# A change to a kernel

A Trainium2 kernel in raw Bass for eight cores. Each change is traced through the code before it is run; then its result is given, and at the end why.

## The inputs

From the reference program:

~~~python
D_MODEL = 1024
BATCH = 8
SEQ = 2048
DEPTH = 1
PLE_DIM = 256
POOL_WIDTH = D_MODEL // 2
POOL_GROUPS = 4
POOL_GROUP_DIM = POOL_WIDTH // POOL_GROUPS
POOL_WINDOWS = (2, 4, 8, 16)
SB_HEAD_DIM = 64
SB_HEADS = (D_MODEL // 2) // SB_HEAD_DIM
SB_WIDTH = SB_HEADS * SB_HEAD_DIM
Q_BLOCK = 128
N_BRANCHES = 2
OFF_Q = POOL_WIDTH
OFF_K = OFF_Q + SB_WIDTH
OFF_V = OFF_K + SB_WIDTH
OFF_GATE = OFF_V + SB_WIDTH
IN_WIDTH = OFF_GATE + N_BRANCHES * D_MODEL
N_GROUPS = 4
EXPERTS_PER_GROUP = 8
TOP_K_IN_GROUP = 2
D_EXPERT = D_MODEL // 2
LN_EPS = 1e-5
DEEPNORM_ALPHA = (2.0 * DEPTH) ** 0.25
DEEPNORM_BETA = (8.0 * DEPTH) ** -0.25
def setup_inputs(seed: int = 0) -> dict:
    key = jax.random.key(seed)
    ks = jax.random.split(key, 24)
    L, D = DEPTH, D_MODEL
    def nrm(k, shape, scale):
        return jax.random.normal(k, shape, jnp.float32) * scale
    col_scale = jnp.concatenate([
        jnp.ones((POOL_WIDTH + 2 * SB_WIDTH,), jnp.float32),
        jnp.full((SB_WIDTH,), DEEPNORM_BETA, jnp.float32),
        jnp.ones((N_BRANCHES * D,), jnp.float32)])
    return {
        "x": nrm(ks[0], (BATCH, SEQ, D), 1.0),
        "p": nrm(ks[1], (DEPTH, BATCH, SEQ, PLE_DIM), 1.0),
        "w_in": nrm(ks[2], (L, D, IN_WIDTH), D ** -0.5) * col_scale,
        "w_pool": nrm(ks[3], (L, POOL_GROUPS, POOL_GROUP_DIM, POOL_GROUP_DIM), POOL_GROUP_DIM ** -0.5),
        "pool_scale": 1.0 + nrm(ks[4], (L, POOL_WIDTH), 0.1),
        "w_pu": nrm(ks[5], (L, POOL_WIDTH, D), DEEPNORM_BETA * POOL_WIDTH ** -0.5),
        "w_au": nrm(ks[6], (L, SB_WIDTH, D), DEEPNORM_BETA * SB_WIDTH ** -0.5),
        "w_o": nrm(ks[7], (L, D, D), DEEPNORM_BETA * D ** -0.5),
        "ln1_g": 1.0 + nrm(ks[8], (L, D), 0.02),
        "ln1_b": nrm(ks[9], (L, D), 0.02),
        "w_rg": nrm(ks[10], (L, D, N_GROUPS), D ** -0.5),
        "b_rg": nrm(ks[11], (L, N_GROUPS), 0.01),
        "w_re": nrm(ks[12], (L, N_GROUPS, D, EXPERTS_PER_GROUP), D ** -0.5),
        "b_re": nrm(ks[13], (L, N_GROUPS, EXPERTS_PER_GROUP), 0.01),
        "w_eg": nrm(ks[14], (L, N_GROUPS, EXPERTS_PER_GROUP, D, D_EXPERT), DEEPNORM_BETA * D ** -0.5),
        "w_eu": nrm(ks[15], (L, N_GROUPS, EXPERTS_PER_GROUP, D, D_EXPERT), DEEPNORM_BETA * D ** -0.5),
        "w_ed": nrm(ks[16], (L, N_GROUPS, EXPERTS_PER_GROUP, D_EXPERT, D), DEEPNORM_BETA * D_EXPERT ** -0.5),
        "w_pg": nrm(ks[17], (L, D, D), D ** -0.5),
        "w_pp": nrm(ks[18], (L, PLE_DIM, D), DEEPNORM_BETA * PLE_DIM ** -0.5),
        "ln2_g": 1.0 + nrm(ks[19], (L, D), 0.02),
        "ln2_b": nrm(ks[20], (L, D), 0.02),
    }
~~~

## The kernel

This version passes the check below. Parts that the changes do not touch are left out, as marked.

~~~python
import numpy as np
from contextlib import ExitStack
import concourse.bass as bass
import concourse.mybir as mybir
from concourse.bass_utils import run_bass_kernel_spmd
F32 = mybir.dt.float32
BF16 = mybir.dt.bfloat16
AF = mybir.ActivationFunctionType
ALU = mybir.AluOpType
AX = mybir.AxisListType
S = 2048
D = 1024
NT = S // 128
ALPHA = 2.0 ** 0.25
EPS = 1e-5
NEXP = 32
WIN = (2, 4, 8, 16)
ARENA_KB = 207
CB = 144
HB = CB // 2
CO = 128
NTHR = -(-(S - CB) // CO)
NOV = max(min(n * NTHR, (2 * S - n * (CB - CO + 1)) // CO) for n in range(1, NEXP + 1))
NROW = NEXP * CB + NOV * CO
NSEQ = NEXP + NOV
assert NOV == NEXP - 1
U32 = mybir.dt.uint32
I32 = mybir.dt.int32
T_ONE = 12 + NTHR
T_K = T_ONE + 32
T_E = T_K + 32
T_J = T_E + 32
T_P = T_J + NOV
NTAB = T_P + 1
ZCOL = NROW * D // 128
ZCUT = [(a, min(4096, ZCOL - a)) for a in range(0, ZCOL, 4096)]
assert ZCOL % 1024 == 0
NZ = len(ZCUT) + -(-2 * NOV // 8)
def build():
    nc = bass.Bass("TRN2", target_bir_lowering=False)
    def din(name, shape):
        return nc.dram_tensor(name, list(shape), F32, kind="ExternalInput").ap()
# ... lines 43 to 64 left out
    xs_dram = nc.dram_tensor("xsorted", [NROW, D], BF16).ap()
    ys_dram = nc.dram_tensor("ysorted", [NROW, D], F32).ap()
    acc_dram = nc.dram_tensor("accum", [S, D], F32).ap()
    out_d = nc.dram_tensor("out", [S, D], F32, kind="ExternalOutput").ap()
    with ExitStack() as es:
        arena = es.enter_context(nc.sbuf_tensor("arena", [128, ARENA_KB * 256], F32))
        ps = es.enter_context(nc.psum_tensor("ps", [128, 4096], F32))
        def sem(name):
            return es.enter_context(nc.semaphore(name))
        def R(kb, nkb, dt=F32):
            a = arena[:, int(kb * 256):int((kb + nkb) * 256)]
            return a if dt == F32 else a.bitcast(dt)
        def bank(b, n=1):
            return ps[:, b * 512:(b + n) * 512]
        def k3(ap, k):
            return ap.rearrange("p (k n) -> p k n", k=k)
# ... lines 81 to 91 left out
        XT = k3(R(14, 32, BF16), 8)
        xs = [R(62, 4), R(66, 4)]
        PO = k3(R(46, 16, BF16), 4)
        AO = k3(R(62, 16, BF16), 4)
        QT = k3(R(78, 16, BF16), 4)
# ... lines 97 to 113 left out
        tabs = R(12.25, 0.75)[:, 0:NTAB]
        idbf = R(13, 0.25, BF16)
        zt = R(176, 2, BF16)
        MG = k3(R(78, 32, BF16), 8)
# ... lines 118 to 128 left out
        x1bs = [R(62 + 4 * j, 4) for j in range(3)]
        LOG = k3(R(74, 2.25), NT)
        wr_sb = k3(R(76.5, 1.125), 8)
        tb2 = [R(186, 2), R(188, 2)]
        bnst = [R(13.25, 0.0625)[:, 0:12], R(13.3125, 0.0625)[:, 0:12]]
        STT = k3(R(206, 0.5), NT)
        x1Tfs = [k3(R(190, 4), 8), k3(R(194, 4), 8)]
        XTt = [k3(R(198, 2, BF16), 8), k3(R(200, 2, BF16), 8)]
        sgb = [R(202, 2), R(204, 2)]
        RA, RB = R(46, 2), R(48, 2)
        MA, MB, MC = R(52, 1, BF16), R(53, 1, BF16), R(54, 1, BF16)
        RD, RE_ = R(55, 2), R(57, 2)
        RS = R(59, 3)
        w1g, w2g = R(206.5, 0.0625), R(206.5625, 0.0625)
        idx1, idx2 = R(206.625, 0.0625, U32), R(206.6875, 0.0625, U32)
        widx, oidx = R(206.75, 0.125, U32), R(206.875, 0.125, U32)
        def expert_slot(kb):
            return k3(R(kb, 8, BF16), 8), k3(R(kb + 8, 8, BF16), 8), k3(R(kb + 16, 8, BF16), 4)
        w_b = [expert_slot(110 + 24 * j) for j in range(3)]
        w_o = [expert_slot(78), expert_slot(14)]
        xt_b = [k3(R(46 + 4 * j, 4, BF16)[0:HB, :], 2) for j in range(3)]
        xt_o = [R(58, 2, BF16), R(60, 2, BF16)]
        XTs = [k3(R(62, 2.25, BF16), 8), k3(R(65, 2, BF16), 8)]
        hT = [k3(R(68, 1.125, BF16), 4), k3(R(69.5, 1, BF16), 4)]
        sgx = [[R(71 + 1.125 * d2, kb) for d2 in range(2)] for kb in (1.125, 1)]
        y_b = [k3(R(182 + 8 * j, 8)[0:HB, :], 2) for j in range(2)]
        y_o = [R(198 + 4 * j, 4) for j in range(2)]
        dg = [[R((38 if i < 8 else 102) + i % 8 + 0.5 * q, 0.5) for q in range(2)] for i in range(NT)]
        def xtp(rows):
            return [ps[:, j * 512:(j + 1) * 512].bitcast(BF16)[:, 0:4 * rows].rearrange("p (k n) -> p k n", k=4) for j in range(2)]
        accb = [R(158 + 4 * i, 4) if i < 6 else R(110 + 4 * (i - 6), 4) for i in range(NT)]
        ya = [R(14 + 4 * j, 4) for j in range(6)]
        yb = [R(78 + 4 * j, 4) for j in range(6)]
        ob = [R(46 + 4 * j, 4) for j in range(4)]
        bnst2 = [R(13.25, 0.0625)[:, 0:12], R(13.3125, 0.0625)[:, 0:12]]
        STT2 = k3(R(62, 0.5), NT)
        d_ident = sem("d_ident")
        d_cst = sem("d_cst")
        d_misc = sem("d_misc")
        d_xs = [sem("d_xs0"), sem("d_xs1")]
        s_cbf = sem("s_cbf")
        s_xtp = sem("s_xtp")
        s_xta = sem("s_xta")
# ... lines 172 to 208 left out
        d_xr = [sem("d_xr0"), sem("d_xr1")]
        d_acc = [sem("d_acc0"), sem("d_acc1"), sem("d_acc2")]
        s_y = sem("s_y")
        s_r = sem("s_r")
# ... lines 213 to 241 left out
        d_wd = [sem("d_wd%d" % j) for j in range(3)]
        d_xb = [sem("d_xb%d" % j) for j in range(3)]
        d_xo = [sem("d_xo%d" % j) for j in range(2)]
        d_og = [sem("d_og%d" % j) for j in range(2)]
        d_ou = [sem("d_ou%d" % j) for j in range(2)]
        d_od = [sem("d_od%d" % j) for j in range(2)]
        d_yb = [sem("d_yb%d" % j) for j in range(2)]
        d_yo = [sem("d_yo%d" % j) for j in range(2)]
        s_dg = sem("s_dg")
        s_tr = sem("s_tr")
        s_xta2 = sem("s_xta2")
        s_xtd2 = sem("s_xtd2")
        s_g = sem("s_g")
        s_u = sem("s_u")
        s_sg = sem("s_sg")
        s_h = sem("s_h")
# ... lines 258 to 275 left out
        EV = []
        ca = cd = turn = 0
        for n in range(80):
            if n < 32 and n % 8 >= 4:
                ca += 1
            elif n < 48:
                turn += 1
                if turn % 2:
                    cd += 1
                else:
                    ca += 1
            else:
                ca += 1
                cd += 1
            EV.append((ca, cd))
        NSTEP = [0, 1, 3, 6, 10]
        UN = [(h, hf, kb) for h in range(8) for hf in range(2) for kb in range(8 * hf + 7, -1, -1)]
        NU = len(UN)
        C0 = [max(kb * 128 - hf * 1024, 0) for (h, hf, kb) in UN]
        DIAG = [kb * 128 >= hf * 1024 for (h, hf, kb) in UN]
        FIRST = [kb == 8 * hf + 7 for (h, hf, kb) in UN]
        FILL = [c0 % 512 != 0 for c0 in C0]
# ... lines 298 to 301 left out
        def pieces(c0):
            return [(c0, 512), (512, 1024)] if c0 < 512 else [(c0, 1024)]
        def base(s):
            return s % 2 == 0
        def rows_of(s):
            return CB if base(s) else CO
        def chunks_of(s):
            return [(0, HB), (HB, CB)] if base(s) else [(0, CO)]
        nY = [s // 2 * 3 + s % 2 * 2 for s in range(NSEQ + 1)]
        nDN = [2 * n for n in nY]
        GATES = [(pair, cc, tc) for pair in range(2) for cc in range(4) for tc in range(4)]
        @block.sync
        def _(sp):
# ... lines 315 to 326 left out
            def win_block(dst, cb):
                return sp.dma_start(out=dst, in_=win_d[:, cb * 512:(cb + 1) * 512].rearrange("(k p) n -> p k n", p=128))
# ... lines 329 to 334 left out
            sp.wait_ge(s_zt, 1)
            zrows = xs_dram.rearrange("r d -> (r d)").rearrange("(p n) -> p n", p=128)
            for (a, w) in ZCUT:
                sp.dma_start(out=zrows[:, a:a + w].rearrange("p (r n) -> p r n", n=1024), in_=zt[:, 0:1024].unsqueeze(1).to_broadcast([128, w // 1024, 1024])).then_inc(d_z, 16)
            orows = ys_dram[NEXP * CB:NROW, :].rearrange("(p r) (h n) -> p (r h) n", p=128, h=2)
            for a in range(0, 2 * NOV, 8):
                w = min(8, 2 * NOV - a)
                sp.dma_start(out=orows[:, a:a + w, :], in_=zt.bitcast(F32).unsqueeze(1).to_broadcast([128, w, 512])).then_inc(d_z, 16)
            sp.dma_start(out=tabs, in_=tab_d).then_inc(d_tab, 16)
            sp.wait_ge(s_gp, len(GATES))
            sp.dma_start(out=wr_sb, in_=wr_d.rearrange("(k p) n -> p k n", p=128)).then_inc(d_wr, 16)
            for i in range(NT + 2):
                if i < NT:
                    if i >= 2:
                        sp.wait_ge(s_r, i - 1)
                    sp.dma_start(out=xr[i % 2], in_=x_d[i * 128:(i + 1) * 128, :]).then_inc(d_xr[i % 2], 16)
                if i >= 2:
                    t = i - 2
                    sp.wait_ge(s_acc, 2 * t + 2)
                    sp.dma_start(out=acc_dram[t * 128:(t + 1) * 128, :], in_=x1bs[t % 3]).then_inc(d_acc[t % 3], 16)
            sp.wait_ge(s_x1, NT)
            sp.dma_start(out=g_bc, in_=ln2g_d.partition_broadcast(128)).then_inc(d_ln2, 16)
            sp.dma_start(out=b_bc, in_=ln2b_d.partition_broadcast(128)).then_inc(d_ln2, 16)
            def load_rows(e):
                sp.dma_start(out=xt_b[e % 3], in_=xs_dram[e * CB:(e + 1) * CB, :].rearrange("(p q) n -> p q n", q=2)).then_inc(d_xb[e % 3], 16)
            sp.wait_ge(s_idx, 2)
            sp.wait_ge(d_sc, 16 * 2 * NT)
            for t in range(3):
                sp.wait_ge(d_acc[t], 16 * ((NT - t + 2) // 3))
            for e in range(3):
                load_rows(e)
            for e in range(NEXP):
                if e + 3 < NEXP:
                    sp.wait_ge(s_tr, 2 * e + 1)
                    load_rows(e + 3)
                sp.wait_ge(s_ya, nY[2 * e + 1])
                sp.wait_ge(s_yd, nY[2 * e + 1])
                sp.dma_start(out=ys_dram[e * CB:(e + 1) * CB, :].rearrange("(p q) n -> p q n", q=2), in_=y_b[e % 2]).then_inc(d_yb[e % 2], 16)
                if e >= NEXP - 3:
                    g = e - (NEXP - 3)
                    sp.wait_ge(s_dn, nDN[2 * e + 1])
                    for i in range(6 * g, min(6 * g + 6, NT)):
                        sp.dma_start(out=accb[i], in_=acc_dram[i * 128:(i + 1) * 128, :]).then_inc(d_al[g], 16)
            for i in range(NT):
                sp.wait_ge(n_b, i + 1)
                sp.dma_start(out=out_d[i * 128:(i + 1) * 128, :], in_=ob[i % 4]).then_inc(d_out[i % 4], 16)
            for j in range(4):
                sp.wait_ge(d_out[j], 16 * (NT // 4))
        @block.tensor
        def _(pe):
            pe.wait_ge(d_ident, 16)
            for i in range(NT):
                b = i % 2
                pe.wait_ge(d_xs[b], 16 * (i // 2 + 1))
                if i >= 2:
                    pe.wait_ge(s_xta, i - 1)
                    pe.wait_ge(s_xtd, i - 1)
                for k in range(8):
                    ins = pe.transpose(out=ps[:, b * 1024 + k * 128: b * 1024 + (k + 1) * 128], in_=xs[b][:, k * 128:(k + 1) * 128], identity=ident)
                ins.then_inc(s_xtp, 1)
            def free_bank(n):
                if n >= 8:
                    if EV[n - 8][0]:
                        pe.wait_ge(s_eva, EV[n - 8][0])
                    pe.wait_ge(s_evd, EV[n - 8][1])
            def proj(n, w, m, tc):
                free_bank(n)
                for k in range(8):
                    ins = pe.matmul(bank(n % 8), lhsT=w[:, k, m * 128:(m + 1) * 128], rhs=XT[:, k, tc * 512:(tc + 1) * 512], start=(k == 0), stop=(k == 7))
                ins.then_inc(s_grp, 1)
# ... lines 405 to 433 left out
            def scores(u):
                h, hf, kb = UN[u]
                if u >= 2:
                    pe.wait_ge(s_e, u - 1)
                for (a, b) in pieces(C0[u]):
                    ins = pe.matmul(Zb[u % 2][:, a:b], lhsT=NKTp[:, h, kb * 128:(kb + 1) * 128], rhs=QT[:, h // 2, hf * 1024 + a: hf * 1024 + b], start=True, stop=True)
                ins.then_inc(s_z, 1)
            def sums(u):
                h, hf, kb = UN[u]
                sp_u = SPb[u % 2]
                if DIAG[u]:
                    pe.wait_ge(s_spm, nDIAG[u + 1])
                else:
                    pe.wait_ge(s_sp, u + 1)
                if u >= 1:
# ... lines 449 to 457 left out
            def mix(u):
                h, hf, kb = UN[u]
                if DIAG[u]:
                    pe.wait_ge(s_am, nDIAG[u + 1])
                    if nFILL[u + 1]:
                        pe.wait_ge(s_a0, nFILL[u + 1])
                else:
                    pe.wait_ge(s_a, u + 1)
                if FIRST[u] and nFIRST[u]:
                    pe.wait_ge(s_ao, nFIRST[u])
                for j in range(C0[u] // 512, 2):
# ... lines 469 to 497 left out
            def out_proj(i):
                if i >= 1:
                    pe.wait_ge(s_r, i)
                for hh in range(2):
                    for k in range(8):
                        ins = pe.matmul(bank(hh), lhsT=MG[:, k, i * 128:(i + 1) * 128], rhs=wo_bf[:, k, hh * 512:(hh + 1) * 512], start=(k == 0), stop=(k == 7))
                ins.then_inc(s_y, 1)
            def flip(i):
                pe.wait_ge(s_x1, i + 1)
                if i >= 1:
                    pe.wait_ge(s_ta, 2 * i)
                    pe.wait_ge(s_td, 2 * i)
                for k in range(8):
                    ins = pe.transpose(out=ps[:, 1024 + k * 128: 1024 + (k + 1) * 128], in_=x1bs[i % 3][:, k * 128:(k + 1) * 128], identity=ident)
                ins.then_inc(s_t1, 1)
            def heads(i):
# ... lines 514 to 527 left out
                        pe.wait_ge(s_log, i + 1)
                    for k in range(8):
                        ins = pe.matmul(bank(4 + hh), lhsT=XTt[b][:, k, :], rhs=wpg_bf[:, k, hh * 512:(hh + 1) * 512], start=(k == 0), stop=(k == 7))
                    ins.then_inc(s_pg, 1)
                    if i >= 1:
                        pe.wait_ge(s_tb, 2 * i - hh)
                    for k in range(2):
                        ins = pe.matmul(bank(6 + hh), lhsT=pT[:, k, i * 128:(i + 1) * 128], rhs=wpp_bf[:, k, hh * 512:(hh + 1) * 512], start=(k == 0), stop=(k == 1))
                    ins.then_inc(s_pp, 1)
            for it in range(NT + 2):
                if it < NT:
                    out_proj(it)
                if it >= 2:
                    heads(it - 2)
                if 1 <= it <= NT:
                    flip(it - 1)
            pe.wait_ge(s_mask, 1)
            pe.matmul(bank(0), lhsT=mask01, rhs=MA, start=True, stop=False)
            pe.matmul(bank(0)[:, 32:512], lhsT=ones_bf, rhs=MB[:, 0:480], start=False, stop=True)
            pe.matmul(bank(1)[:, 0:32], lhsT=ones_bf, rhs=MB[:, 480:512], start=True, stop=True).then_inc(s_rank, 1)
            def rows_T(s):
                n = s // 2
                if base(s):
                    pe.wait_ge(d_xb[n % 3], 16 * (n // 3 + 1))
                else:
                    pe.wait_ge(d_xo[n % 2], 16 * (n // 2 + 1))
                if s >= 1:
                    pe.wait_ge(s_xta2, s)
                    pe.wait_ge(s_xtd2, s)
                tp = xtp(rows_of(s))
                for k in range(8):
                    for q, (a, b) in enumerate(chunks_of(s)):
                        rows = xt_b[n % 3][:, q, :] if base(s) else xt_o[n % 2]
                        ins = pe.transpose(out=tp[k // 4][:, k % 4, a:b], in_=rows[:, k * 128:(k + 1) * 128], identity=idbf[0:b - a, 0:b - a])
                ins.then_inc(s_tr, 1)
            def gate_up(s):
                n, rows = s // 2, rows_of(s)
                pe.wait_ge(s_xta2, s + 1)
                pe.wait_ge(s_xtd2, s + 1)
                wg, wu, wd = w_b[n % 3] if base(s) else w_o[n % 2]
                for d2 in range(2):
                    if base(s):
                        pe.wait_ge(d_wg[n % 3], 16 * (n // 3 + 1))
                    else:
                        pe.wait_ge(d_og[n % 2], 16 * (n // 2 + 1))
                    if s >= 1:
                        pe.wait_ge(s_sg, 2 * s + d2 - 1)
                    for c in range(2):
                        for k in range(8):
                            ins = pe.matmul(bank(2 + d2)[:, c * rows:(c + 1) * rows], lhsT=wg[:, k, (2 * d2 + c) * 128:(2 * d2 + c + 1) * 128], rhs=XTs[s % 2][:, k, :], start=(k == 0), stop=(k == 7))
                    ins.then_inc(s_g, 1)
                    if base(s):
                        pe.wait_ge(d_wu[n % 3], 16 * (n // 3 + 1))
                    else:
                        pe.wait_ge(d_ou[n % 2], 16 * (n // 2 + 1))
                    if s >= 1:
                        pe.wait_ge(s_h, 2 * s + d2 - 1)
                    for c in range(2):
                        for k in range(8):
                            ins = pe.matmul(bank(4 + d2)[:, c * rows:(c + 1) * rows], lhsT=wu[:, k, (2 * d2 + c) * 128:(2 * d2 + c + 1) * 128], rhs=XTs[s % 2][:, k, :], start=(k == 0), stop=(k == 7))
                    ins.then_inc(s_u, 1)
            def down(s):
                n = s // 2
                pe.wait_ge(s_h, 2 * s + 2)
                if base(s):
                    pe.wait_ge(d_wd[n % 3], 16 * (n // 3 + 1))
                else:
                    pe.wait_ge(d_od[n % 2], 16 * (n // 2 + 1))
                wd = (w_b[n % 3] if base(s) else w_o[n % 2])[2]
                for m, (a, b) in enumerate(chunks_of(s)):
                    for hh in range(2):
                        if nY[s] + m:
                            pe.wait_ge(s_yd if hh else s_ya, nY[s] + m)
                        for dc in range(4):
                            ins = pe.matmul(bank(6 + hh)[0:b - a, :], lhsT=hT[s % 2][:, dc, a:b], rhs=wd[:, dc, hh * 512:(hh + 1) * 512], start=(dc == 0), stop=(dc == 3))
                        ins.then_inc(s_dn, 1)
            pe.wait_ge(s_idx, 1)
            rows_T(0)
            for s in range(NSEQ + 1):
                if s + 1 < NSEQ:
                    rows_T(s + 1)
                if s < NSEQ:
                    gate_up(s)
                if s >= 1:
                    down(s - 1)
            pe.wait_ge(s_dg, 2 * NT)
            for i in range(NT):
                b = i % 6
                pe.wait_ge(d_al[i // 6], 16 * min(6, NT - i // 6 * 6))
                if i == 0:
                    pe.wait_ge(s_ya, nY[NSEQ])
                    pe.wait_ge(s_yd, nY[NSEQ])
                if i >= 4:
                    pe.wait_ge(n_nrm, i - 3)
                pe.wait_ge(d_ga[b], 16 * (i // 6 + 1))
                pe.wait_ge(d_gb[b], 16 * (i // 6 + 1))
                for hh in range(2):
                    to = bank(i % 4 * 2 + hh)
                    half = slice(hh * 512, (hh + 1) * 512)
                    pe.matmul(to, lhsT=ident, rhs=accb[i][:, half], start=True, stop=False)
                    pe.matmul(to, lhsT=dg[i][0], rhs=ya[b][:, half], start=False, stop=False)
# ... lines 629 to 631 left out
        def _(act):
            for i in range(NT):
                act.wait_ge(s_xtp, i + 1)
                act.copy(out=XT[:, 0:4, i * 128:(i + 1) * 128], in_=k3(bank(2 * (i % 2)), 4)).then_inc(s_xta, 1)
            act.wait_ge(d_misc, 64)
            turn = 0
            for g in range(4):
                for tc in range(4):
                    turn += 1
                    if turn % 2 == 0:
                        act.wait_ge(s_grp, 8 * g + tc + 1)
                        if g:
                            act.wait_ge(s_pooled, g)
                            act.wait_ge(s_edge, NSTEP[g])
                        act.copy(out=up[:, tc * 512:(tc + 1) * 512], in_=bank((8 * g + tc) % 8)).then_inc(s_eva, 1)
                for tc in range(4):
                    n = 8 * g + 4 + tc
                    act.wait_ge(s_grp, n + 1)
                    act.activation(out=PO[:, g, tc * 512:(tc + 1) * 512], in_=bank(n % 8), func=AF.Identity, scale=pscale[:, g:g + 1]).then_inc(s_eva, 1)
            for n in range(32, 48):
                turn += 1
                if turn % 2 == 0:
                    m, tc = (n - 32) // 4, n % 4
                    act.wait_ge(s_grp, n + 1)
                    act.copy(out=QT[:, m, tc * 512:(tc + 1) * 512], in_=bank(n % 8)).then_inc(s_eva, 1)
            act.wait_ge(s_zk, 1)
            for n in range(48, 64):
# ... lines 659 to 662 left out
            for i in range(NT):
                n = 64 + i
                act.wait_ge(s_grp, n + 1)
                act.copy(out=Vp[:, i, :, 0, 0:64], in_=bank(n % 8).rearrange("p (m r d) -> p m r d", m=4, r=2)[:, :, 0, :]).then_inc(s_eva, 1)
            def soft(u):
                c0 = C0[u]
                zb = u % 2
                act.wait_ge(s_z, u + 1)
                act.activation(out=Eb[zb][:, c0:], in_=Zb[zb][:, c0:], func=AF.Exp, scale=-1.0).then_inc(s_e, 1)
                if u >= 2:
                    act.wait_ge(s_pb, u - 1)
                    act.wait_ge(s_s, nADD[u - 1])
                act.wait_ge(s_e, u + 1)
                act.activation(out=SPb[zb][:, c0:], in_=Eb[zb][:, c0:], func=AF.Ln, bias=1.0).then_inc(s_sp, 1)
            def weights(u):
                c0 = C0[u]
                zb = u % 2
                act.wait_ge(s_pb, u + 1)
                if u >= 2:
                    act.wait_ge(s_o, u - 1)
                act.activation(out=Ab[zb][:, c0:], in_=PBp[:, c0:], func=AF.Exp, scale=-1.0).then_inc(s_a, 1)
# ... lines 684 to 696 left out
            for it in range(NT + 2):
                if 1 <= it <= NT:
                    i = it - 1
                    act.wait_ge(s_x1, i + 1)
                    act.copy(out=X1B[:, i, :], in_=x1bs[i % 3]).then_inc(s_xb, 1)
                if it < NT:
                    i = it
                    st = STT[:, i, :]
                    act.wait_ge(s_nb, i + 1)
                    if i >= 3:
                        act.wait_ge(d_acc[i % 3], 16 * (i // 3))
                    act.activation(out=x1bs[i % 3], in_=rbufs[i % 2], func=AF.Identity, scale=st[:, 2:3], bias=st[:, 3:4]).then_inc(s_nrm, 1)
                if it >= 2:
                    i = it - 2
                    for hh in (1, 0):
                        act.wait_ge(s_pg, 2 * i + 2 - hh)
                        if i >= 1:
                            act.wait_ge(s_tb, 2 * i - hh)
                        act.activation(out=sgb[hh], in_=bank(4 + hh), func=AF.Sigmoid).then_inc(s_sgb, 1)
                if 1 <= it <= NT:
                    i = it - 1
                    act.wait_ge(s_t1, i + 1)
                    if i >= 2:
                        act.wait_ge(s_pg, 2 * (i - 1))
                    act.copy(out=XTt[i % 2][:, 0:4, :], in_=k3(bank(2), 4)).then_inc(s_ta, 1)
                    act.wait_ge(s_td, 2 * i + 1)
                    act.copy(out=XTt[i % 2][:, 4:8, :], in_=k3(bank(3), 4)).then_inc(s_ta, 1)
            act.wait_ge(s_ex, 1)
            act.activation(out=RS[:, 64:128], in_=RS[:, 64:128], func=AF.Exp).then_inc(s_exa, 1)
            act.wait_ge(s_ex, 2)
            act.activation(out=RS[:, 32:48], in_=RS[:, 32:48], func=AF.Exp).then_inc(s_exa, 1)
            def rows_a(s):
                act.wait_ge(s_tr, s + 1)
                if s >= 2:
                    act.wait_ge(s_u, 2 * (s - 1))
                act.copy(out=XTs[s % 2][:, 0:4, :], in_=xtp(rows_of(s))[0]).then_inc(s_xta2, 1)
            def silu(s):
                for d2 in range(2):
                    act.wait_ge(s_g, 2 * s + d2 + 1)
                    if s >= 1:
                        act.wait_ge(s_h, 2 * s + d2 - 1)
                    act.activation(out=sgx[s % 2][d2], in_=bank(2 + d2)[:, 0:2 * rows_of(s)], func=AF.Silu).then_inc(s_sg, 1)
            def out_a(s):
                n = s // 2
                if n >= 2:
                    act.wait_ge((d_yb if base(s) else d_yo)[n % 2], 16 * (n // 2))
                for m, (a, b) in enumerate(chunks_of(s)):
                    act.wait_ge(s_dn, nDN[s] + 2 * m + 1)
                    act.copy(out=y_b[n % 2][:, m, 0:512] if base(s) else y_o[n % 2][:, 0:512], in_=bank(6)[0:b - a, :]).then_inc(s_ya, 1)
            rows_a(0)
            for s in range(NSEQ + 1):
                if s + 1 < NSEQ:
                    rows_a(s + 1)
                if s < NSEQ:
                    silu(s)
                if s >= 1:
                    out_a(s - 1)
            for it in range(NT + 1):
                if it < NT:
                    st = STT2[:, it, :]
                    act.wait_ge(n_mv, it + 1)
                    act.activation(out=st[:, 4:5], in_=st[:, 1:2], func=AF.Sqrt, bias=EPS).then_inc(n_sd, 1)
                if it >= 1:
                    i = it - 1
                    st = STT2[:, i, :]
                    act.wait_ge(n_nb, i + 1)
                    if i >= 4:
                        act.wait_ge(d_out[i % 4], 16 * (i // 4))
                    act.activation(out=ob[i % 4], in_=ps[:, i % 4 * 1024:i % 4 * 1024 + 1024], func=AF.Identity, scale=st[:, 2:3], bias=st[:, 3:4]).then_inc(n_nrm, 1)
        @block.vector
        def _(dve):
            for i in range(NT):
                dve.wait_ge(s_xtp, i + 1)
# ... lines 770 to 819 left out
            for u in range(NU):
                h, hf, kb = UN[u]
                c0 = C0[u]
                if kb > 0:
                    if FIRST[u]:
                        dve.wait_ge(s_s0, nFIRST[u + 1])
                    else:
                        dve.wait_ge(s_s, nADD[u])
                    if DIAG[u]:
                        dve.wait_ge(s_spm, nDIAG[u + 1])
                    else:
                        dve.wait_ge(s_sp, u + 1)
                    dve.wait_ge(s_pb, u + 1)
                    dve.tensor_tensor(out=Sb[:, c0:], in0=Sb[:, c0:], in1=SPb[u % 2][:, c0:], op=ALU.add).then_inc(s_s, 1)
                else:
                    pb = (h % 2) * 64
                    dve.wait_ge(s_o, u + 1)
# ... lines 837 to 849 left out
                def then(ins):
                    nonlocal n
                    n += 1
                    ins.then_inc(rstd, 1)
                    dve.wait_ge(rstd, n)
# ... lines 855 to 904 left out
            T = NT
            nq = [0]
            def chain(ins):
                ins.then_inc(s_q, 1)
                nq[0] += 1
                dve.wait_ge(s_q, nq[0])
            def bc(a2, n):
                return a2.unsqueeze(2).to_broadcast([128, T, n])
            def tabrow(o, n, t=T):
                return tabs[:, o:o + n].unsqueeze(1).to_broadcast([128, t, n])
# ... lines 915 to 919 left out
            def first_of(mask, n, o):
                chain(dve.tensor_tensor(out=mask, in0=mask, in1=tabrow(o, n), op=ALU.mult))
                chain(dve.reduce_max(out=gm, in_=mask, axis=AX.X))
                chain(dve.tensor_tensor(out=mask, in0=mask, in1=bc(gm, n), op=ALU.is_equal))
            def four(ap):
                return ap.rearrange("p (t g e) -> p t g e", t=T, g=4)
            def by_group(m8):
                return m8.unsqueeze(2).to_broadcast([128, T, 4, 8])
# ... lines 928 to 948 left out
            for sh in (1, 2, 4, 8):
                w = 32 * sh
                dve.tensor_copy(out=dst[:, 0:w], in_=src[:, 0:w])
                chain(dve.tensor_tensor(out=dst[:, w:512], in0=src[:, w:512], in1=src[:, 0:512 - w], op=ALU.add))
                src, dst = dst, (MC if dst is MB else MB)
            chain(dve.tensor_copy(out=MB, in_=MC))
            dve.tensor_copy(out=MA[:, 0:2], in_=MA[:, 0:2]).then_inc(s_mask, 1)
# ... lines 956 to 971 left out
            chain(dve.tensor_tensor(out=df, in0=ovi, in1=ov, op=ALU.subtract))
            chain(dve.scalar_tensor_tensor(out=df, in0=df, scalar=float(CO), in1=tabs[:, T_K:T_K + 32], op0=ALU.mult, op1=ALU.add))
            rk = bank(0)
            chain(dve.scalar_tensor_tensor(out=RB.rearrange("p (t e) -> p t e", t=T), in0=rk.rearrange("p (t e) -> p t e", t=T), scalar=float(CB),
                                           in1=df.unsqueeze(1).to_broadcast([128, T, 32]), op0=ALU.is_ge, op1=ALU.mult))
            chain(dve.tensor_tensor(out=RB, in0=RB, in1=rk, op=ALU.add))
            chain(dve.tensor_tensor(out=RB.rearrange("p (t e) -> p t e", t=T), in0=RB.rearrange("p (t e) -> p t e", t=T), in1=tabrow(T_E, 32), op=ALU.add))
            chain(dve.tensor_tensor(out=four(RA), in0=four(RB), in1=gm4, op=ALU.mult))
            chain(dve.tensor_tensor(out=four(RD), in0=four(RA), in1=by_group(mk1), op=ALU.mult))
            chain(dve.reduce_sum(out=gm, in_=RD.rearrange("p (t e) -> p t e", t=T), axis=AX.X))
            chain(dve.tensor_tensor(out=four(RE_), in0=four(RA), in1=by_group(mk2), op=ALU.mult))
            chain(dve.reduce_sum(out=m1, in_=RE_.rearrange("p (t e) -> p t e", t=T), axis=AX.X))
            chain(dve.tensor_copy(out=idx1, in_=gm))
            chain(dve.tensor_copy(out=idx2, in_=m1))
            dve.tensor_copy(out=RS[:, 0:1], in_=RS[:, 0:1]).then_inc(s_idx, 1)
            half = (NOV + 1) // 2
            for a in range(0, NOV, half):
                n = min(half, NOV - a)
                c3 = RA[:, 0:n * 32].rearrange("p (j e) -> p j e", e=32)
                chain(dve.tensor_tensor(out=c3, in0=ovi.unsqueeze(1).to_broadcast([128, n, 32]), in1=tabs[:, T_J + a:T_J + a + n].unsqueeze(2).to_broadcast([128, n, 32]), op=ALU.is_le))
                chain(dve.reduce_sum(out=RB[:, a:a + n], in_=c3, axis=AX.X))
            chain(dve.tensor_scalar(out=RB[:, 0:NOV], in0=RB[:, 0:NOV], scalar1=128.0, scalar2=tabs[:, T_P:T_P + 1], op0=ALU.mult, op1=ALU.add))
            chain(dve.tensor_copy(out=widx[:, 0:NOV], in_=RB[:, 0:NOV]))
            tj = tabs[:, T_J:T_J + NOV]
            chain(dve.tensor_scalar(out=RB[:, 0:NOV], in0=tj, scalar1=ovi[:, 31:32], scalar2=float(2 * NROW), op0=ALU.is_ge, op1=ALU.mult))
            chain(dve.scalar_tensor_tensor(out=RB[:, 0:NOV], in0=tj, scalar=float(CO), in1=RB[:, 0:NOV], op0=ALU.mult, op1=ALU.add))
            dve.tensor_scalar(out=oidx[:, 0:NOV], in0=RB[:, 0:NOV], scalar1=tabs[:, T_P:T_P + 1], scalar2=float(NEXP * CB), op0=ALU.add, op1=ALU.add).then_inc(s_idx, 1)
            def rows_d(s):
                dve.wait_ge(s_tr, s + 1)
                if s >= 2:
                    dve.wait_ge(s_u, 2 * (s - 1))
                dve.tensor_copy(out=XTs[s % 2][:, 4:8, :], in_=xtp(rows_of(s))[1]).then_inc(s_xtd2, 1)
            def act_mul(s):
                if s >= 2:
                    dve.wait_ge(s_dn, nDN[s - 1])
                for d2 in range(2):
                    dve.wait_ge(s_u, 2 * s + d2 + 1)
                    dve.wait_ge(s_sg, 2 * s + d2 + 1)
                    dve.tensor_tensor(out=hT[s % 2][:, 2 * d2:2 * d2 + 2, :], in0=k3(bank(4 + d2)[:, 0:2 * rows_of(s)], 2), in1=k3(sgx[s % 2][d2], 2), op=ALU.mult).then_inc(s_h, 1)
            def out_d2(s):
                n = s // 2
                if n >= 2:
                    dve.wait_ge((d_yb if base(s) else d_yo)[n % 2], 16 * (n // 2))
                for m, (a, b) in enumerate(chunks_of(s)):
                    dve.wait_ge(s_dn, nDN[s] + 2 * m + 2)
                    dve.tensor_copy(out=y_b[n % 2][:, m, 512:1024] if base(s) else y_o[n % 2][:, 512:1024], in_=bank(7)[0:b - a, :]).then_inc(s_yd, 1)
            rows_d(0)
            for s in range(NSEQ + 1):
                if s + 1 < NSEQ:
                    rows_d(s + 1)
                if s < NSEQ:
                    act_mul(s)
                if s >= 1:
                    out_d2(s - 1)
            dve.wait_ge(d_ln2, 32)
            for it in range(NT + 2):
                if it < NT:
                    st, bn = STT2[:, it, :], bnst2[it % 2]
                    dve.wait_ge(n_sum, it + 1)
                    dve.bn_stats(out=bn[:, 0:6], in_=bank(it % 4 * 2)).then_inc(n_bn, 1)
                    dve.bn_stats(out=bn[:, 6:12], in_=bank(it % 4 * 2 + 1)).then_inc(n_bn, 1)
                    dve.wait_ge(n_bn, 2 * it + 2)
                    dve.bn_aggr(out=st[:, 0:2], in_=bn).then_inc(n_mv, 1)
                if 1 <= it <= NT:
                    st = STT2[:, it - 1, :]
                    dve.wait_ge(n_sd, it)
                    dve.reciprocal(out=st[:, 2:3], in_=st[:, 4:5]).then_inc(n_rstd, 1)
                    dve.wait_ge(n_rstd, it)
                    dve.scalar_tensor_tensor(out=st[:, 3:4], in0=st[:, 0:1], scalar=-1.0, in1=st[:, 2:3], op0=ALU.mult, op1=ALU.mult).then_inc(n_nb, 1)
                if it >= 2:
# ... lines 1042 to 1047 left out
        def _(pool):
            pool.wait_ge(d_cst, 16)
            pool.tensor_copy(out=cbf_flat, in_=cstf[:, 0:384]).then_inc(s_cbf, 1)
            pool.wait_ge(d_ident, 16)
            pool.tensor_copy(out=idbf, in_=ident).then_inc(s_cbf, 1)
            pool.wait_ge(d_wpool, 16)
            pool.tensor_copy(out=wpool_bf, in_=wpool_st).then_inc(s_wpool, 1)
# ... lines 1055 to 1082 left out
            def fill(u):
                if FIRST[u]:
                    if u:
                        pool.wait_ge(s_pb, u)
                        pool.wait_ge(s_s, nADD[u])
                    pool.memset(Sb, 0.0).then_inc(s_s0, 1)
                if FILL[u]:
                    if u >= 2:
                        pool.wait_ge(s_o, u - 1)
                    c0 = C0[u]
                    pool.memset(Ab[u % 2][:, c0 // 512 * 512:c0], 0.0).then_inc(s_a0, 1)
            def mask_sp(u):
                if DIAG[u]:
                    c0 = C0[u]
                    pool.wait_ge(s_sp, u + 1)
                    pool.tensor_tensor(out=SPb[u % 2][:, c0:c0 + 128], in0=SPb[u % 2][:, c0:c0 + 128], in1=mask01, op=ALU.mult).then_inc(s_spm, 1)
            def mask_a(u):
                if DIAG[u]:
                    c0 = C0[u]
                    pool.wait_ge(s_a, u + 1)
                    pool.tensor_tensor(out=Ab[u % 2][:, c0:c0 + 128], in0=Ab[u % 2][:, c0:c0 + 128], in1=mask01, op=ALU.mult).then_inc(s_am, 1)
# ... lines 1104 to 1114 left out
            def gate_block(slot, cb):
                return pool.dma_start(out=gw[slot], in_=win_d[:, cb * 512:(cb + 1) * 512].rearrange("(k p) n -> p k n", p=128))
# ... lines 1117 to 1133 left out
            def flat(w):
                return w.rearrange("p k n -> p (k n)")
            def load_gate(e):
                pool.dma_start(out=flat(w_b[e % 3][0]), in_=weg_d[e * 128:(e + 1) * 128, :]).then_inc(d_wg[e % 3], 16)
            def load_up(e):
                pool.dma_start(out=flat(w_b[e % 3][1]), in_=weu_d[e * 128:(e + 1) * 128, :]).then_inc(d_wu[e % 3], 16)
            def load_down(e):
                pool.dma_start(out=flat(w_b[e % 3][2]), in_=wed_d[e * 128:(e + 1) * 128, :]).then_inc(d_wd[e % 3], 16)
            def fetch(o, m, w_d, arrived):
                pool.indirect_dma_start(out=flat(w_o[o % 2][m]), out_offset=None, in_=w_d, in_offset=bass.IndirectOffsetOnAxis(ap=widx[:, o:o + 1], axis=0),
                                        bounds_check=last_w, oob_is_err=False).then_inc(arrived[o % 2], 16)
            def fetch_rows(o):
                pool.indirect_dma_start(out=xt_o[o % 2], out_offset=None, in_=xs_dram, in_offset=bass.IndirectOffsetOnAxis(ap=oidx[:, o:o + 1], axis=0),
                                        bounds_check=last_r, oob_is_err=False).then_inc(d_xo[o % 2], 16)
            pool.wait_ge(d_misc, 64)
            for i in range(NT):
# ... lines 1150 to 1168 left out
            for i in range(NT):
                for idx in (idx1, idx2):
                    pool.indirect_dma_start(out=xs_dram, out_offset=bass.IndirectOffsetOnAxis(ap=idx[:, i:i + 1], axis=0), in_=X1B[:, i, :], in_offset=None).then_inc(d_sc, 16)
            pool.wait_ge(s_idx, 2)
            fetch(0, 0, weg_d, d_og)
# ... lines 1174 to 1181 left out
            for i in range(NT):
                for q, w in enumerate((w1g, w2g)):
                    pool.tensor_scalar(out=dg[i][q], in0=ident, scalar1=w[:, i:i + 1], scalar2=None, op0=ALU.mult).then_inc(s_dg, 1)
            for s in range(NSEQ):
                n = s // 2
                pool.wait_ge(s_u, 2 * s + 2)
                if base(s):
                    if n + 3 < NEXP:
                        load_gate(n + 3)
                        load_up(n + 3)
                        pool.wait_ge(s_dn, nDN[s + 1])
                        load_down(n + 3)
                else:
                    if n + 2 < NOV:
                        fetch_rows(n + 2)
                        fetch(n + 2, 0, weg_d, d_og)
# ... lines 1198 to 1201 left out
                    pool.wait_ge(s_yd, nY[s + 1])
                    pool.indirect_dma_start(out=ys_dram, out_offset=bass.IndirectOffsetOnAxis(ap=oidx[:, n:n + 1], axis=0), in_=y_o[n % 2], in_offset=None,
                                            bounds_check=last_r, oob_is_err=False).then_inc(d_yo[n % 2], 16)
            for j in range(2):
                pool.wait_ge(d_yb[j], 16 * ((NEXP - j + 1) // 2))
                pool.wait_ge(d_yo[j], 16 * ((NOV - j + 1) // 2))
            for i in range(NT):
                b = i % 6
                if i >= 6:
                    pool.wait_ge(n_sum, i - 5)
                pool.indirect_dma_start(out=ya[b], out_offset=None, in_=ys_dram, in_offset=bass.IndirectOffsetOnAxis(ap=idx1[:, i:i + 1], axis=0)).then_inc(d_ga[b], 16)
                pool.indirect_dma_start(out=yb[b], out_offset=None, in_=ys_dram, in_offset=bass.IndirectOffsetOnAxis(ap=idx2[:, i:i + 1], axis=0)).then_inc(d_gb[b], 16)
    return nc
def make_tables():
    e = np.arange(32)
    row = np.concatenate([np.arange(4, 0, -1), np.arange(8, 0, -1), CB + CO * np.arange(NTHR), np.ones(32),
                          (NEXP - 1) * CB - CB * e, CB * e, np.arange(NOV)]).astype(np.float32)
    return np.concatenate([np.broadcast_to(row, (128, row.size)), np.arange(128, dtype=np.float32)[:, None]], axis=1).astype(np.float32)
def make_consts():
    j = np.arange(128)
    triU = (j[:, None] >= j[None, :]).astype(np.float32)
    ones = np.ones((128, 128), np.float32)
    mask01 = (j[:, None] < j[None, :]).astype(np.float32)
    rcs = np.zeros((4, 16), np.float32)
    for g, w in enumerate(WIN):
        rcs[g] = 1.0 / np.minimum(np.arange(1, 17), w)
    rcs = np.broadcast_to(rcs.reshape(1, 64), (128, 64))
    return np.ascontiguousarray(np.concatenate([triU, ones, mask01, rcs], axis=1).astype(np.float32))
# ... lines 1230 to 1261 left out
~~~

## The check

Each version is built for the chip and then run in the instruction-level simulator with its race detector on. The run must end, and the outputs must be finite and agree with the reference within bounds. A version can fail by a data race, a semaphore race, a deadlock, NaN or inf, wrong values, a read of memory that it has not written, or a refusal by the build. The simulator fills memory that was never written with NaN and refuses most reads of bytes that still belong to an earlier tile.

## Change 1, to the kernel above

~~~diff
--- before.py
+++ after.py
@@ -146,9 +146,9 @@
             return k3(R(kb, 8, BF16), 8), k3(R(kb + 8, 8, BF16), 8), k3(R(kb + 16, 8, BF16), 4)
         w_b = [expert_slot(110 + 24 * j) for j in range(3)]
         w_o = [expert_slot(78), expert_slot(14)]
-        xt_b = [k3(R(46 + 4 * j, 4, BF16)[0:HB, :], 2) for j in range(3)]
         xt_o = [R(58, 2, BF16), R(60, 2, BF16)]
-        XTs = [k3(R(62, 2.25, BF16), 8), k3(R(65, 2, BF16), 8)]
+        XT_b = [k3(R(46 + 4 * j, 2.25, BF16), 8) for j in range(3)]
+        XT_o = k3(R(65, 2, BF16), 8)
         hT = [k3(R(68, 1.125, BF16), 4), k3(R(69.5, 1, BF16), 4)]
         sgx = [[R(71 + 1.125 * d2, kb) for d2 in range(2)] for kb in (1.125, 1)]
         y_b = [k3(R(182 + 8 * j, 8)[0:HB, :], 2) for j in range(2)]
@@ -356,7 +356,7 @@
             sp.dma_start(out=g_bc, in_=ln2g_d.partition_broadcast(128)).then_inc(d_ln2, 16)
             sp.dma_start(out=b_bc, in_=ln2b_d.partition_broadcast(128)).then_inc(d_ln2, 16)
             def load_rows(e):
-                sp.dma_start(out=xt_b[e % 3], in_=xs_dram[e * CB:(e + 1) * CB, :].rearrange("(p q) n -> p q n", q=2)).then_inc(d_xb[e % 3], 16)
+                sp.dma_start_transpose(out=XT_b[e % 3], in_=xs_dram[e * CB:(e + 1) * CB, :]).then_inc(d_xb[e % 3], 16)
             sp.wait_ge(s_idx, 2)
             sp.wait_ge(d_sc, 16 * 2 * NT)
             for t in range(3):
@@ -365,11 +365,11 @@
                 load_rows(e)
             for e in range(NEXP):
                 if e + 3 < NEXP:
-                    sp.wait_ge(s_tr, 2 * e + 1)
+                    sp.wait_ge(s_u, 4 * e + 2)
                     load_rows(e + 3)
                 sp.wait_ge(s_ya, nY[2 * e + 1])
                 sp.wait_ge(s_yd, nY[2 * e + 1])
-                sp.dma_start(out=ys_dram[e * CB:(e + 1) * CB, :].rearrange("(p q) n -> p q n", q=2), in_=y_b[e % 2]).then_inc(d_yb[e % 2], 16)
+                sp.dma_start(out=ys_dram[e * CB:(e + 1) * CB, :].rearrange("(q p) n -> p q n", q=2), in_=y_b[e % 2]).then_inc(d_yb[e % 2], 16)
                 if e >= NEXP - 3:
                     g = e - (NEXP - 3)
                     sp.wait_ge(s_dn, nDN[2 * e + 1])
@@ -545,25 +545,23 @@
             pe.matmul(bank(0), lhsT=mask01, rhs=MA, start=True, stop=False)
             pe.matmul(bank(0)[:, 32:512], lhsT=ones_bf, rhs=MB[:, 0:480], start=False, stop=True)
             pe.matmul(bank(1)[:, 0:32], lhsT=ones_bf, rhs=MB[:, 480:512], start=True, stop=True).then_inc(s_rank, 1)
-            def rows_T(s):
-                n = s // 2
-                if base(s):
-                    pe.wait_ge(d_xb[n % 3], 16 * (n // 3 + 1))
-                else:
-                    pe.wait_ge(d_xo[n % 2], 16 * (n // 2 + 1))
-                if s >= 1:
-                    pe.wait_ge(s_xta2, s)
-                    pe.wait_ge(s_xtd2, s)
-                tp = xtp(rows_of(s))
+            def rows_T(o):
+                pe.wait_ge(d_xo[o % 2], 16 * (o // 2 + 1))
+                if o >= 1:
+                    pe.wait_ge(s_xta2, o)
+                    pe.wait_ge(s_xtd2, o)
                 for k in range(8):
-                    for q, (a, b) in enumerate(chunks_of(s)):
-                        rows = xt_b[n % 3][:, q, :] if base(s) else xt_o[n % 2]
-                        ins = pe.transpose(out=tp[k // 4][:, k % 4, a:b], in_=rows[:, k * 128:(k + 1) * 128], identity=idbf[0:b - a, 0:b - a])
+                    ins = pe.transpose(out=xtp(CO)[k // 4][:, k % 4, :], in_=xt_o[o % 2][:, k * 128:(k + 1) * 128], identity=idbf)
                 ins.then_inc(s_tr, 1)
             def gate_up(s):
                 n, rows = s // 2, rows_of(s)
-                pe.wait_ge(s_xta2, s + 1)
-                pe.wait_ge(s_xtd2, s + 1)
+                if base(s):
+                    pe.wait_ge(d_xb[n % 3], 16 * (n // 3 + 1))
+                    xT = XT_b[n % 3]
+                else:
+                    pe.wait_ge(s_xta2, n + 1)
+                    pe.wait_ge(s_xtd2, n + 1)
+                    xT = XT_o
                 wg, wu, wd = w_b[n % 3] if base(s) else w_o[n % 2]
                 for d2 in range(2):
                     if base(s):
@@ -574,7 +572,7 @@
                         pe.wait_ge(s_sg, 2 * s + d2 - 1)
                     for c in range(2):
                         for k in range(8):
-                            ins = pe.matmul(bank(2 + d2)[:, c * rows:(c + 1) * rows], lhsT=wg[:, k, (2 * d2 + c) * 128:(2 * d2 + c + 1) * 128], rhs=XTs[s % 2][:, k, :], start=(k == 0), stop=(k == 7))
+                            ins = pe.matmul(bank(2 + d2)[:, c * rows:(c + 1) * rows], lhsT=wg[:, k, (2 * d2 + c) * 128:(2 * d2 + c + 1) * 128], rhs=xT[:, k, :], start=(k == 0), stop=(k == 7))
                     ins.then_inc(s_g, 1)
                     if base(s):
                         pe.wait_ge(d_wu[n % 3], 16 * (n // 3 + 1))
@@ -584,7 +582,7 @@
                         pe.wait_ge(s_h, 2 * s + d2 - 1)
                     for c in range(2):
                         for k in range(8):
-                            ins = pe.matmul(bank(4 + d2)[:, c * rows:(c + 1) * rows], lhsT=wu[:, k, (2 * d2 + c) * 128:(2 * d2 + c + 1) * 128], rhs=XTs[s % 2][:, k, :], start=(k == 0), stop=(k == 7))
+                            ins = pe.matmul(bank(4 + d2)[:, c * rows:(c + 1) * rows], lhsT=wu[:, k, (2 * d2 + c) * 128:(2 * d2 + c + 1) * 128], rhs=xT[:, k, :], start=(k == 0), stop=(k == 7))
                     ins.then_inc(s_u, 1)
             def down(s):
                 n = s // 2
@@ -602,10 +600,9 @@
                             ins = pe.matmul(bank(6 + hh)[0:b - a, :], lhsT=hT[s % 2][:, dc, a:b], rhs=wd[:, dc, hh * 512:(hh + 1) * 512], start=(dc == 0), stop=(dc == 3))
                         ins.then_inc(s_dn, 1)
             pe.wait_ge(s_idx, 1)
-            rows_T(0)
             for s in range(NSEQ + 1):
-                if s + 1 < NSEQ:
-                    rows_T(s + 1)
+                if base(s) and s // 2 < NOV:
+                    rows_T(s // 2)
                 if s < NSEQ:
                     gate_up(s)
                 if s >= 1:
@@ -725,11 +722,14 @@
             act.activation(out=RS[:, 64:128], in_=RS[:, 64:128], func=AF.Exp).then_inc(s_exa, 1)
             act.wait_ge(s_ex, 2)
             act.activation(out=RS[:, 32:48], in_=RS[:, 32:48], func=AF.Exp).then_inc(s_exa, 1)
-            def rows_a(s):
-                act.wait_ge(s_tr, s + 1)
-                if s >= 2:
-                    act.wait_ge(s_u, 2 * (s - 1))
-                act.copy(out=XTs[s % 2][:, 0:4, :], in_=xtp(rows_of(s))[0]).then_inc(s_xta2, 1)
+            def rows_a(o):
+                if o == 0:
+                    for t in range(3):
+                        act.wait_ge(d_acc[t], 16 * ((NT - t + 2) // 3))
+                act.wait_ge(s_tr, o + 1)
+                if o >= 1:
+                    act.wait_ge(s_u, 4 * o)
+                act.copy(out=XT_o[:, 0:4, :], in_=xtp(CO)[0]).then_inc(s_xta2, 1)
             def silu(s):
                 for d2 in range(2):
                     act.wait_ge(s_g, 2 * s + d2 + 1)
@@ -743,10 +743,9 @@
                 for m, (a, b) in enumerate(chunks_of(s)):
                     act.wait_ge(s_dn, nDN[s] + 2 * m + 1)
                     act.copy(out=y_b[n % 2][:, m, 0:512] if base(s) else y_o[n % 2][:, 0:512], in_=bank(6)[0:b - a, :]).then_inc(s_ya, 1)
-            rows_a(0)
             for s in range(NSEQ + 1):
-                if s + 1 < NSEQ:
-                    rows_a(s + 1)
+                if base(s) and s // 2 < NOV:
+                    rows_a(s // 2)
                 if s < NSEQ:
                     silu(s)
                 if s >= 1:
@@ -996,11 +995,14 @@
             chain(dve.tensor_scalar(out=RB[:, 0:NOV], in0=tj, scalar1=ovi[:, 31:32], scalar2=float(2 * NROW), op0=ALU.is_ge, op1=ALU.mult))
             chain(dve.scalar_tensor_tensor(out=RB[:, 0:NOV], in0=tj, scalar=float(CO), in1=RB[:, 0:NOV], op0=ALU.mult, op1=ALU.add))
             dve.tensor_scalar(out=oidx[:, 0:NOV], in0=RB[:, 0:NOV], scalar1=tabs[:, T_P:T_P + 1], scalar2=float(NEXP * CB), op0=ALU.add, op1=ALU.add).then_inc(s_idx, 1)
-            def rows_d(s):
-                dve.wait_ge(s_tr, s + 1)
-                if s >= 2:
-                    dve.wait_ge(s_u, 2 * (s - 1))
-                dve.tensor_copy(out=XTs[s % 2][:, 4:8, :], in_=xtp(rows_of(s))[1]).then_inc(s_xtd2, 1)
+            def rows_d(o):
+                if o == 0:
+                    for t in range(3):
+                        dve.wait_ge(d_acc[t], 16 * ((NT - t + 2) // 3))
+                dve.wait_ge(s_tr, o + 1)
+                if o >= 1:
+                    dve.wait_ge(s_u, 4 * o)
+                dve.tensor_copy(out=XT_o[:, 4:8, :], in_=xtp(CO)[1]).then_inc(s_xtd2, 1)
             def act_mul(s):
                 if s >= 2:
                     dve.wait_ge(s_dn, nDN[s - 1])
@@ -1015,10 +1017,9 @@
                 for m, (a, b) in enumerate(chunks_of(s)):
                     dve.wait_ge(s_dn, nDN[s] + 2 * m + 2)
                     dve.tensor_copy(out=y_b[n % 2][:, m, 512:1024] if base(s) else y_o[n % 2][:, 512:1024], in_=bank(7)[0:b - a, :]).then_inc(s_yd, 1)
-            rows_d(0)
             for s in range(NSEQ + 1):
-                if s + 1 < NSEQ:
-                    rows_d(s + 1)
+                if base(s) and s // 2 < NOV:
+                    rows_d(s // 2)
                 if s < NSEQ:
                     act_mul(s)
                 if s >= 1:
~~~

### Trace

1. The diff in order.
 - Layout: `xt_b` and the paired `XTs` go. `XT_b` is three slots of [128, 8, 144] bf16 at 46, 50 and 54 KiB; `XT_o` is one [128, 8, 128] at 65 KiB.
 - SP: `load_rows` becomes `dma_start_transpose` on `d_xb`; its reuse wait moves from `s_tr` to `s_u`; the `y_b` store changes from `(p q)` to `(q p)`.
 - PE: `rows_T` runs for overflow blocks only (banks 0 and 1, `s_tr`, `d_xo`); `gate_up` waits on `d_xb` or `s_xta2`/`s_xtd2` and reads `xT`.
 - ACT and DVE: `rows_a`/`rows_d` run per overflow block, gain `d_acc` waits, and write `XT_o`. The three loops call these helpers on even s with s//2 < 31.

2. Is the transposing DMA legal? The source is `xs_dram[e * CB:(e + 1) * CB, :]`, bf16, 144 rows by 1024 columns. The Trainium skill's page on DMA requires HWDGE issue, an SBUF destination, a 2-byte dtype, a partition dimension that is a multiple of 16, and 32-byte alignment. SP is HWDGE and 144 = 9·16. The slots start at whole KiB, and the k stride is 144·2 = 288 = 9·32 bytes. 8·144·2 = 2304 bytes is exactly 2.25 KiB. The printed constraints are met; the builder's handling of a three-dimensional output [128, 8, 144] is the part no line settles.

3. Can two transpose streams meet? The same page warns of silent corruption between streams. The new transposes come from SP alone. Pool's `fetch`, `fetch_rows` and scatters are indirect copies with no transpose argument, and the printed code shows no other transposing DMA. One stream remains.

4. Does row order still agree? Before, column a+p of chunk q held row 2p+q, and the store undid that. Now column r is row r, with `XT_b[p, k, r] = x[r, 128k+p]`, matching weights arranged by k. `down` takes columns 0:72 and 72:144 into `y_b[:, 0]` and `y_b[:, 1]`. The store `(q p) n -> p q n` with q=2 sends y_b[p, m] to row 72m+p, so the order is consistent. Feeding a matmul of 144 columns, two per bank, takes 288 of 512 fp32, as before.

5. Is `XT_b` free when first written? It spans 46 to 56.25 KiB, and now all 128 partitions instead of 72. Earlier users include RA (46-48), RB (48-50), MA/MB/MC (52-55) and RD (55-57). SP waits `s_idx, 2`, the completion of the `oidx` instruction, the last printed reader of RB. The chained DVE operations precede it, and PE's reads of MA and MB precede the rank results that DVE consumed. Partitions 72 to 127 fall under the same wait. DRAM is ordered by `d_sc` 16·32 = 512, so scatters have landed; the rows were zeroed by the `zrows` DMAs.

6. Is slot reuse safe? `load_rows(e + 3)` waits `s_u, 4e+2`. Each step adds 2, so step 2e ends at 2·2e+2 = 4e+2. For e=0 that is 2, for e=15 it is 62, for e=28 it is 114. The increment sits on the final up matmul, and the TensorE page states matmuls complete in program order; both gate and up reads are then finished. On the receiving side, `d_xb[n % 3]` ≥ 16·(n//3+1): n=0 needs 16, n=3 needs 32, n=31 needs 176 on slot 1 (n = 1, 4, ..., 31 are eleven loads). PE passed each earlier wait before `s_u` rose, so two loads on one semaphore never overlap.

7. Is `XT_o` safe as a single buffer? Write o waits `s_u, 4o`, the end of step 2o-1: o=1 needs 4, o=30 needs 120. That is the preceding overflow gate/up. Readers: step 2o+1 waits `s_xta2, o+1` and `s_xtd2, o+1`. For o=30, step 61 needs 31, and 31 calls give 31. PSUM banks 0 and 1 are rewritten by `rows_T(o)` only after both copies o-1, through counts o.

8. What did the removed `d_xb` wait in `rows_T(0)` carry? It carried the `d_acc` ordering. `XT_o` at 65-67 overlaps `x1bs[0]` (62-66) and `x1bs[1]` (66-70), which the accumulator stores read. The added loops wait 16·6, 16·5, 16·5 on both engines before their first copy; NT=16 gives 6, 5, 5 stores. hT (68 to 70.5) and sgx (71 to 73.25) are written later on those same engines, so they inherit that wait. For PE, banks 0 and 1 were read as `rk` and totals by DVE before `s_idx` 1, which PE still awaits. `xt_o` data come through `d_xo`, whose first two issues lie in unprinted lines unaltered by the diff.

9. Could the new order deadlock? At s=2o PE runs `rows_T(o)`, `gate_up(2o)`, `down(2o-1)`. ACT and DVE run copy o, then step 2o, then output 2o-1. Copy o needs `gate_up(2o-1)`, issued one iteration earlier and needing only work of steps up to 2o-2 on `s_sg`/`s_h` (2s = all earlier steps). Pool issues `fetch_rows(n+2)` at s=2n+1 after `s_u, 4n+4`, while PE needs it at step 2n+4. Pool's preceding `s_dn` wait for step 2n is met in PE iteration 2n+1. SP at e needs `s_u, 4e+2` before storing y_b of e; step 2e cannot depend on that store, since ACT awaits only the store of n-2. No cycle appears. At s=62 base(s) holds but 31 < 31 fails, so no 32nd flip is attempted, and `gate_up(62)` runs with 31 as the base.

10. Do the tail buffers hold? `ob` at 46-62 overlays XT_b, but ACT writes it after `n_nb`, behind PE's final sums and all gate/up reads. `STT2` at 62 now lies over unused space whose earlier `x1bs[0]` reads DVE has awaited. PE's final sums reuse banks 0 and 1 after `gate_up(61)` saw counts of 31.

11. Weighing: no ordering fault remains in the printed lines. The riskiest new access is the transposing write into `XT_b[e % 3]`, closed by `sp.wait_ge(s_u, 4 * e + 2)` on reuse and `s_idx, 2` at first use. The residual doubt is the builder's acceptance of that transpose form. The forecast is a pass.

Verdict before the run: it passes the check (chance of passing: 80 in 100).

### Result

The version passed the check. It also gave the right result on a Trainium2 chip.

## Why change 1 passed

A near version failed with a data race:

~~~text
RaceCondition: Single-core race (core 0)
WRITE(arena) without proper synchronization with prior op READ(arena) that updates d_acc0 to 96, but this WRITE only waited on d_acc0 >= 80. The prior op is SDMA packets on HWDGE queue of SP (qSPDynamicHW) engines 0,1,2,3,4,5,6,7,8,9,10,11,12,13,14,15 (#85 on engine 0).
Prior Instruction I-180 :  SP DMACopy out=[dt.float32@accum_set+1966080:[[1024, 128], [1, 1024]]] in=[dt.float32@arena_set+15872:[[52992, 128], [1, 1024]]] queue=qSPDynamicHW mode=Copy oob_is_err=True cce_op=AluOpType.bypass single_packet=False ant_dge_precooked=True  update:S[d_acc0]+=16
[cut]
~~~

From that version to this one:

~~~diff
--- before.py
+++ after.py
@@ -724,4 +724,7 @@
             act.activation(out=RS[:, 32:48], in_=RS[:, 32:48], func=AF.Exp).then_inc(s_exa, 1)
             def rows_a(o):
+                if o == 0:
+                    for t in range(3):
+                        act.wait_ge(d_acc[t], 16 * ((NT - t + 2) // 3))
                 act.wait_ge(s_tr, o + 1)
                 if o >= 1:
@@ -994,4 +997,7 @@
             dve.tensor_scalar(out=oidx[:, 0:NOV], in0=RB[:, 0:NOV], scalar1=tabs[:, T_P:T_P + 1], scalar2=float(NEXP * CB), op0=ALU.add, op1=ALU.add).then_inc(s_idx, 1)
             def rows_d(o):
+                if o == 0:
+                    for t in range(3):
+                        dve.wait_ge(d_acc[t], 16 * ((NT - t + 2) // 3))
                 dve.wait_ge(s_tr, o + 1)
                 if o >= 1:
~~~

The easiest break was the first write of `XT_o` at 65-67 KiB, which overlaps `x1bs[0]` (62-66) and `x1bs[1]` (66-70). SP's accumulator stores may still be reading those buffers.

Before the change, ACT and DVE inherited the order from SP. SP waited on `d_acc` before `load_rows`, PE waited on `d_xb` in `rows_T(0)`, and its `s_tr` released the copies. The first `rows_T` now waits on `d_xo`, filled from Pool, and no printed Pool line waits on `d_acc`. The added loops under `if o == 0` restore the order: 16·6, 16·5 and 16·5.

The near version lacks those loops. In its message, source offset 15872 is 15872/256 = 62 KiB, so `x1bs[0]`. Target offset 1966080 is row 1920, so tile 15, the sixth store on `d_acc0`, reaching 96. The writer had seen only 80, which is ACT's `16 * (i // 3)` at i = 15. The write is cut from the message. It is likely ACT's copy into `XT_o[:, 0:4, :]`, 65-66 KiB. DVE's half, over `x1bs[1]`, is the same hazard on `d_acc1` and does not appear in the part of the message shown.

The deciding rule comes from message and code: a compute write must be ordered behind the completion of the DMA still reading its bytes, here by a wait for its full count.

The trace in hindsight. Step 8 decided it: it named the lost `d_acc` ordering, the overlap of 65-67 KiB with `x1bs[0]` and `x1bs[1]`, and the waits of 96, 80 and 80. Step 11 ranked the `XT_b` write as riskiest; the near version's run shows the break at the bytes of step 8 instead. The doubt in steps 2 and 11 about the transposing DMA's three-dimensional output is settled: the build accepted it, and the chip gave the right result. Steps 8 and 9 lean on unprinted lines for the first `fetch_rows` issues.

To carry over. When a change drops a wait or reroutes the first fill of a reused buffer, list every older DMA that reads those bytes, and check that each engine now writing there first still gets that DMA's full count, directly or through a chain.
